# A change to a kernel

A Trainium2 kernel in raw Bass. Each change is traced through the code before it is run; then its result is given, and at the end why.

## The inputs

From the reference program:

~~~python
D_MODEL = 1024
BATCH = 1
SEQ = 256
DEPTH = 1
ATTN_HEADS = 8
ATTN_HEAD_DIM = 64
ATTN_WIDTH = ATTN_HEADS * ATTN_HEAD_DIM
MOBA_BLOCK = 256
MOBA_TOP_K = 3
Q_BLOCK = 128
MLSTM_HEADS = 4
MLSTM_HEAD_DIM = 128
MLSTM_WIDTH = MLSTM_HEADS * MLSTM_HEAD_DIM
MLSTM_CHUNK = 128
CONV_WIDTH = 4
FFN_HIDDEN = -(-8 * D_MODEL // (3 * 256)) * 256
NORM_EPS = 1e-6
IN_SPLITS = (ATTN_WIDTH, ATTN_WIDTH, ATTN_WIDTH,
             MLSTM_WIDTH, MLSTM_WIDTH, MLSTM_WIDTH, MLSTM_WIDTH,
             MLSTM_HEADS, MLSTM_HEADS, D_MODEL, D_MODEL)
IN_WIDTH = sum(IN_SPLITS)
kernel_name = 'hybrid_moba_mlstm_swiglu'
_drawn_inputs = setup_inputs
def setup_inputs(seed: int = 0) -> dict:
    key = jax.random.key(seed)
    ks = jax.random.split(key, 16)
    f32 = jnp.float32
    nrm = lambda k, shp: jax.random.normal(k, shp, f32)
    return {
        'x': nrm(ks[0], (BATCH, SEQ, D_MODEL)),
        'mix_norm_g': 1.0 + 0.02 * nrm(ks[1], (DEPTH, D_MODEL)),
        'w_in': nrm(ks[2], (DEPTH, D_MODEL, IN_WIDTH)) * D_MODEL ** -0.5,
        'conv_qk': nrm(ks[3], (DEPTH, CONV_WIDTH, 2 * MLSTM_WIDTH)) * CONV_WIDTH ** -0.5,
        'b_igate': 0.1 * nrm(ks[4], (DEPTH, MLSTM_HEADS)),
        'b_fgate': jnp.linspace(3.0, 6.0, MLSTM_HEADS, dtype=f32)[None, :] + 0.1 * nrm(ks[5], (DEPTH, MLSTM_HEADS)),
        'mlstm_norm_g': 1.0 + 0.02 * nrm(ks[6], (DEPTH, MLSTM_WIDTH)),
        'w_out_attn': nrm(ks[7], (DEPTH, ATTN_WIDTH, D_MODEL)) * ATTN_WIDTH ** -0.5,
        'w_out_mlstm': nrm(ks[8], (DEPTH, MLSTM_WIDTH, D_MODEL)) * MLSTM_WIDTH ** -0.5,
        'w_o': nrm(ks[9], (DEPTH, D_MODEL, D_MODEL)) * D_MODEL ** -0.5,
        'ffn_norm_g': 1.0 + 0.02 * nrm(ks[10], (DEPTH, D_MODEL)),
        'w_ffn_gate': nrm(ks[11], (DEPTH, D_MODEL, FFN_HIDDEN)) * D_MODEL ** -0.5,
        'w_ffn_up': nrm(ks[12], (DEPTH, D_MODEL, FFN_HIDDEN)) * D_MODEL ** -0.5,
        'w_ffn_down': nrm(ks[13], (DEPTH, FFN_HIDDEN, D_MODEL)) * FFN_HIDDEN ** -0.5,
        'final_norm_g': 1.0 + 0.02 * nrm(ks[14], (D_MODEL,)),
    }
def setup_inputs(seed=0):
    import zlib
    import numpy as np
    out = dict(_drawn_inputs(seed))
    spreads = {}
    factors = {'mix_norm_g': 2.738,
     'b_igate': 64.0,
     'mlstm_norm_g': 5.43,
     'ffn_norm_g': 4.402,
     'final_norm_g': 8.265}
    for name, (base, spread) in spreads.items():
        noise = np.random.default_rng([zlib.crc32(name.encode()), seed]).standard_normal(out[name].shape)
        drawn = base * np.exp(spread * noise) if base else spread * noise
        out[name] = jnp.asarray(drawn.astype(out[name].dtype))
    for name, factor in factors.items():
        out[name] = (out[name] * factor).astype(out[name].dtype)
    return out
~~~

## The kernel

This version passes the check below. Parts that the changes do not touch are left out, as marked.

~~~python
from contextlib import ExitStack
import concourse.bass as bass
from concourse import mybir
ALU = mybir.AluOpType
ACT = mybir.ActivationFunctionType
F32 = mybir.dt.float32
F32R = mybir.dt.float32r
BF16 = mybir.dt.bfloat16
P = 128
S = 256
T = S // P
D = 1024
KT = D // P
H_A, D_A = 8, 64
H_M, D_M = 4, 128
W_A, W_M = H_A * D_A, H_M * D_M
CONV = 4
F = 2816
EPS = 1e-6
MASKED = -1e30
LOWEST = -3.0e38
Q_A, K_A, V_A = 0, W_A, 2 * W_A
Q_M = 3 * W_A
K_M, V_M, O_M = Q_M + W_M, Q_M + 2 * W_M, Q_M + 3 * W_M
I_M = Q_M + 4 * W_M
G_A = I_M + 2 * H_M
G_M = G_A + D
CH = 2048
RAW = 3
RING = 6
BLOCKS = [Q_M, K_M, Q_A, K_A, V_A, V_M, O_M, G_A, G_A + 512, G_M, G_M + 512]
FEATURE_MAJOR = 4
GATES = 7
NB = len(BLOCKS)
C_OUT = 2 * NB
C_WO = C_OUT + 4
C_FFN = C_WO + 4
FG = F // 256
FIRST = 0
HALVES = (slice(0, D // 2), slice(D // 2, D))
WARM = 32
AHEAD = 4
def slot_of(c):
    return c % RING
def build(nc, x, mix_norm_g, w_in, conv_qk, b_igate, b_fgate, mlstm_norm_g, w_out_attn,
          w_out_mlstm, w_o, ffn_norm_g, w_ffn_gate, w_ffn_up, w_ffn_down, final_norm_g, out):
    x_d = x[0].rearrange("(t p) n -> p t n", p=P)
    out_d = out[0].rearrange("(t p) n -> p t n", p=P)
    w_in_k = w_in[0].rearrange("(k p) n -> p k n", p=P)
    wo_k = w_o[0].rearrange("(k p) n -> p k n", p=P)
    woa_k = w_out_attn[0].rearrange("(k p) n -> p k n", p=P)
    wom_k = w_out_mlstm[0].rearrange("(k p) n -> p k n", p=P)
    gate_k = w_ffn_gate[0].rearrange("(k p) n -> p k n", p=P)
    up_k = w_ffn_up[0].rearrange("(k p) n -> p k n", p=P)
    down_k = w_ffn_down[0].rearrange("(k p) n -> p k n", p=P)
    with ExitStack() as ctx:
        def sb(name, shape, dt=F32):
            return ctx.enter_context(nc.sbuf_tensor(name, shape, dt))
        def sem(name):
            return ctx.enter_context(nc.semaphore(name))
        w_raw = sb("w_raw", [P, RAW, CH])
        w_hi = sb("w_hi", [P, RING, CH], F32R)
        w_lo = sb("w_lo", [P, RING, CH], F32R)
        hT_hi = sb("hT_hi", [P, KT, S], F32R)
        hT_lo = sb("hT_lo", [P, KT, S], F32R)
        yT_hi = sb("yT_hi", [P, 8, S], F32R)
        yT_lo = sb("yT_lo", [P, 8, S], F32R)
# ... lines 68 to 76 left out
        ident = sb("ident", [P, P])
# ... lines 78 to 97 left out
        rb_t = region_b[:, :].rearrange("p (t n) -> p t n", t=T)
        qk_m = region_a[:, :].rearrange("p (f n) -> p f n", f=8)
        qk_a = region_b[:, :].rearrange("p (f n) -> p f n", f=8)
        hid = region_a[:, 0:1024].rearrange("p (s n) -> p s n", s=2)
# ... lines 102 to 119 left out
        pp = ctx.enter_context(nc.psum_tensor("pp", [P, 4, 512], F32))
        pa = ctx.enter_context(nc.psum_tensor("pa", [P, 4, 512], F32))
# ... lines 122 to 129 left out
        chunk_loaded = [sem(f"chunk_loaded{s}") for s in range(RAW)]
        hi_ready = sem("hi_ready")
        lo_ready = sem("lo_ready")
        chunk_used = sem("chunk_used")
# ... lines 134 to 153 left out
        hT_lo_set = sem("hT_lo_set")
# ... lines 155 to 195 left out
        m_hi_set = sem("m_hi_set")
        m_lo_set = sem("m_lo_set")
        wo_half = sem("wo_half")
        x2_ready = sem("x2_ready")
        silu_f_done = sem("silu_f_done")
        hid_turned = sem("hid_turned")
        prod_done = sem("prod_done")
        a_hi_set = sem("a_hi_set")
        a_lo_set = sem("a_lo_set")
        ffn_out_done = sem("ffn_out_done")
        x3_ready = sem("x3_ready")
        gained = sem("gained")
        out00_ready, out01_ready, out10_ready, out11_ready = (sem(f"out{n}_ready") for n in ("00", "01", "10", "11"))
# ... lines 209 to 211 left out
        def chunk_source(c):
            if c < C_OUT:
                b, h = divmod(c, 2)
                if b < FEATURE_MAJOR or b >= GATES:
                    return w_in_k[:, :, BLOCKS[b] + 256 * h:BLOCKS[b] + 256 * (h + 1)]
                return w_in_k[:, 4 * h:4 * h + 4, BLOCKS[b]:BLOCKS[b] + 512]
            if c < C_WO:
                n, m = divmod(c - C_OUT, 2)
                return (woa_k, wom_k)[m][:, :, 512 * n:512 * (n + 1)]
            if c < C_FFN:
                h, n = divmod(c - C_WO, 2)
                return wo_k[:, 4 * h:4 * h + 4, 512 * n:512 * (n + 1)]
            return (gate_k, up_k)[c - C_FFN][:, :, 0:256]
        def as_source(ap, src):
            return ap.rearrange("p (k n) -> p k n", n=src.shape[-1])
        @block.sync
        def _(sp):
            def load(c, src):
                if c >= RAW:
                    sp.wait_ge(lo_ready, c - RAW + 1)
                if c == RAW:
                    sp.wait_ge(first_half_lo, 1)
                if c == 0:
                    sp.dma_start(as_source(w_raw[:, 0, 0:CH // 2], src), src[:, 0:4]).then_inc(first_half_loaded, 16)
                    sp.dma_start(as_source(w_raw[:, 0, CH // 2:CH], src), src[:, 4:8]).then_inc(chunk_loaded[0], 16)
                else:
                    sp.dma_start(as_source(w_raw[:, c % RAW, :], src), src).then_inc(chunk_loaded[c % RAW], 16)
            sp.dma_start(x_t[:, 0], x_d[:, 0]).then_inc(x_loaded[0], 16)
            sp.dma_start(x_t[:, 1], x_d[:, 1]).then_inc(x_loaded[1], 16)
            sp.dma_start(gain_mix, mix_norm_g[0:1, :].to_broadcast([P, D])).then_inc(gmix_loaded, 16)
            for c in range(C_FFN + 2):
                load(c, chunk_source(c))
                if c == 0:
                    sp.dma_start(vec_rows[0:4, :], mlstm_norm_g.rearrange("a (h p) -> (a h) p", p=P)).then_inc(vec_loaded, 16)
                    sp.dma_start(vec_rows[4:36, :], conv_qk.rearrange("a j (f p) -> (a j f) p", p=P)).then_inc(vec_loaded, 16)
                    with nc.allow_non_contiguous_dma(reason="four biases"):
                        sp.dma_start(b_if[:, 0:1], b_igate.rearrange("a h -> h a")).then_inc(bif_loaded, 16)
                        sp.dma_start(b_if[:, 1:2], b_fgate.rearrange("a h -> h a")).then_inc(bif_loaded, 16)
                if c == 1:
                    with nc.allow_non_contiguous_dma(reason="eight gate columns"):
                        sp.dma_start(wif_raw, w_in_k[:, :, I_M:I_M + 2 * H_M]).then_inc(wif_loaded, 16)
                if c == 25:
                    sp.wait_ge(prob_turned, H_A // 2)
                    sp.dma_start(x_sb[:, :].rearrange("p (t n) -> p t n", t=T), x_d).then_inc(x_reloaded, 16)
                    sp.wait_ge(pv_done, H_A // 2)
                    sp.dma_start(gain_ffn, ffn_norm_g[0:1, :].to_broadcast([P, D])).then_inc(gain_ffn_loaded, 16)
                    sp.wait_ge(num_done, H_M)
                    sp.dma_start(gain_fin, final_norm_g.rearrange("(a n) -> a n", a=1).to_broadcast([P, D])
                                 ).then_inc(gain_fin_loaded, 16)
            with sp.Fori(0, (FG - 1) // 2) as i:
                for j in range(2):
                    c = C_FFN + 2 + 3 * j
                    srcs = (gate_k[:, :, bass.ds(i * 512 + 256 * (1 + j), 256)],
                            up_k[:, :, bass.ds(i * 512 + 256 * (1 + j), 256)],
                            down_k[:, bass.ds(i * 4 + 2 * j, 2), :])
                    for r, src in enumerate(srcs):
                        slot = (c + r) % RAW
                        sp.wait_ge(lo_ready, i * 6 + (c + r - RAW + 1))
                        n = 1024 if r == 2 else 256
                        sp.dma_start(w_raw[:, slot, :].rearrange("p (k n) -> p k n", n=n), src
                                     ).then_inc(chunk_loaded[slot], 16)
            c = C_FFN + 2 + 3 * (FG - 1)
            load(c, down_k[:, 2 * (FG - 1):2 * FG, :])
            for ready, t, h in ((out00_ready, 0, 0), (out01_ready, 0, 1), (out10_ready, 1, 0)):
                sp.wait_ge(ready, 1)
                sp.dma_start(out_d[:, t, HALVES[h]], rb_t[:, t, HALVES[h]]).then_inc(stored, 16)
            sp.wait_ge(stored, 16 * 4)
        @block.gpsimd
        def _(pool):
            steps = [0]
            def link(ins):
                steps[0] += 1
                ins.then_inc(pool_step, 1)
                pool.wait_ge(pool_step, steps[0])
            def rsqrt(n):
                pool.wait_ge(sumsq_done, 2 * n + 1)
                link(nc.gpsimd.tensor_scalar(meansq[:, n:n + 1], sumsq[:, 2 * n:2 * n + 1], EPS, None, ALU.add))
                pool.wait_ge(sumsq_done, 2 * n + 2)
                link(nc.gpsimd.tensor_tensor(meansq[:, n:n + 1], meansq[:, n:n + 1],
                                             sumsq[:, 2 * n + 1:2 * n + 2], ALU.add))
                nc.gpsimd.tensor_tensor(rstd[:, n:n + 1], meansq[:, n:n + 1], minus_half[:, 0:1],
                                        ALU.pow).then_inc(rstd_done, 1)
            nc.gpsimd.memset(minus_half[:, :], -0.5).then_inc(squares_warm, 1)
            link(nc.gpsimd.memset(ident[:, :], 0.0))
            nc.gpsimd.affine_select(out=ident[:, :], in_=ident[:, :], compare_op=ALU.not_equal, fill=1.0,
                                    base=0, pattern=[[-1, P]], channel_multiplier=1).then_inc(ident_set, 1)
            nc.gpsimd.memset(wif_pad, 0.0).then_inc(wif_zeroed, 1)
            for t in range(T):
                rsqrt(t)
            pool.wait_ge(first_half_hi, 1)
            nc.gpsimd.tensor_tensor(w_lo[:, 0, 0:CH // 2], w_raw[:, 0, 0:CH // 2],
                                    w_hi[:, 0, 0:CH // 2].bitcast(F32), ALU.subtract).then_inc(first_half_lo, 1)
            nc.gpsimd.memset(row_one, 1.0).then_inc(ones_set, 1)
            link(nc.gpsimd.memset(sel, 0.0))
            link(nc.gpsimd.affine_select(out=sel.rearrange("p (h n) -> p h n", h=H_M),
                                    in_=sel.rearrange("p (h n) -> p h n", h=H_M),
                                    compare_op=ALU.not_equal, fill=-1.0, base=0,
                                    pattern=[[-1, H_M], [0, P]], channel_multiplier=1))
            nc.gpsimd.affine_select(out=sel.rearrange("p (h n) -> p h n", h=H_M),
                                    in_=sel.rearrange("p (h n) -> p h n", h=H_M),
                                    compare_op=ALU.not_equal, fill=-1.0, base=-32,
                                    pattern=[[-1, H_M], [0, P]], channel_multiplier=1).then_inc(sel_set, 1)
            link(nc.gpsimd.iota(dist[:, 0:128], pattern=[[1, 128]], base=0, channel_multiplier=-1,
                                allow_small_or_imprecise_dtypes=True))
            link(nc.gpsimd.iota(dist[:, 128:384], pattern=[[1, 256]], base=-128, channel_multiplier=-1,
                                allow_small_or_imprecise_dtypes=True))
            for h in range(H_A):
                slope = 2.0 ** (-8.0 * (h + 1) / H_A)
                ins = nc.gpsimd.tensor_scalar(alibi[:, h, :], dist, slope * D_A ** 0.5, None, ALU.mult)
            link(ins)
            for lo in (0, 256):
                part = alibi[:, :, lo:lo + 128]
                nc.gpsimd.affine_select(out=part, in_=part, compare_op=ALU.is_ge, fill=MASKED, base=0,
                                        pattern=[[0, H_A], [-1, 128]], channel_multiplier=1
                                        ).then_inc(alibi_set, 1)
            pool.wait_ge(w_exp_done, 2 * H_M)
            for lo in (0, 256):
                part = wm[:, :, lo:lo + 128]
                nc.gpsimd.affine_select(out=part, in_=part, compare_op=ALU.is_ge, fill=0.0, base=0,
                                        pattern=[[0, H_M], [1, 128]], channel_multiplier=-1
                                        ).then_inc(w_masked, 1)
            pool.wait_ge(var_set, H_M)
            link(nc.gpsimd.tensor_scalar(lnv[:, :], mv[:, :, 1], EPS, None, ALU.add))
            nc.gpsimd.tensor_tensor(lnr[:, :], lnv[:, :], minus_half[:, :], ALU.pow).then_inc(lnr_set, 1)
            for n in range(2, 6):
                rsqrt(n)
        @block.scalar
        def _(act):
            def split_hi(c):
                act.wait_ge(chunk_loaded[c % RAW], 16 * (c // RAW + 1))
                if c >= RING:
                    act.wait_ge(chunk_used, c - RING + 1)
                nc.scalar.activation(w_hi[:, slot_of(c), :], w_raw[:, c % RAW, :], ACT.Copy).then_inc(hi_ready, 1)
            def square(n, h, wait, value):
                act.wait_ge(wait, value)
                if n:
                    act.wait_ge(sumsq_done, 2 * n + h - 1)
                half = slice(512 * h, 512 * (h + 1))
                nc.scalar.activation(o_sb[:, half], x_t[:, n % 2, half], ACT.Square, scale=D ** -0.5,
                                     accum_out=sumsq[:, 2 * n + h:2 * n + h + 1]).then_inc(sumsq_done, 1)
            def turn_hi(e, t, banks, which=(0, 1)):
                for b in which:
                    act.wait_ge(turned, 2 * e + b + 1)
                    nc.scalar.activation(hT_hi[:, 4 * b:4 * b + 4, t * P:(t + 1) * P],
                                         banks[b].rearrange("p (k n) -> p k n", k=4), ACT.Copy).then_inc(hT_hi_set, 1)
            def tap3(c):
                b, h = divmod(c, 2)
                act.wait_ge(chunk_used, c + 1)
                if c == 0:
                    act.wait_ge(vcol_set, 1)
                for f in range(2):
                    ft = 4 * b + 2 * h + f
                    col = 4 + 3 * 8 + ft
                    ins = nc.scalar.activation(qk_m[:, ft, :], pp[:, 2 * (b % 2) + h, f * S:(f + 1) * S],
                                               ACT.Copy, scale=vcol[:, col:col + 1])
                ins.then_inc(tap3_done, 1)
            def copy_qk(c):
                b, h = divmod(c, 2)
                act.wait_ge(chunk_used, c + 1)
                ft = 4 * (b - 2) + 2 * h
                nc.scalar.activation(qk_a[:, ft:ft + 2, :],
                                     pp[:, 2 * (b % 2) + h, :].rearrange("p (f n) -> p f n", f=2),
                                     ACT.Copy).then_inc(proj_free[b % 2], 1)
            def read_gate(c):
                b, h = divmod(c, 2)
                act.wait_ge(chunk_used, c + 1)
                n = 2 * ((b - GATES) % 2) + h
                nc.scalar.activation((region_a, region_b)[(b - GATES) // 2][:, 512 * n:512 * (n + 1)],
                                     pp[:, 2 * (b % 2) + h, :], ACT.Sigmoid).then_inc(proj_free[b % 2], 1)
            def merged_hi(j):
                act.wait_ge(merged, j + 1)
                nc.scalar.activation(hT_hi[:, 2 * j:2 * j + 2, :], qk_m[:, 2 * j:2 * j + 2, :], ACT.Copy
                                     ).then_inc(m_hi_set, 1)
            def read_block(b, dst, func):
                for t in range(T):
                    if t == 0:
                        act.wait_ge(tile0_done, b - FEATURE_MAJOR + 1)
                    else:
                        act.wait_ge(chunk_used, 2 * b + 2)
                    nc.scalar.activation(dst(t), pp[:, 2 * (b % 2) + t, :], func).then_inc(proj_free[b % 2], 1)
            def softmax_exp(p):
                act.wait_ge(nsmax_set, p + 1)
                for e in range(2):
                    for lo, hi, q in ((0, 128, 0), (128, 384, 1)):
                        n = 4 * p + 2 * e + q
                        part = prob[:, p % 2, e, lo:hi]
                        ins = nc.scalar.activation(part, part, ACT.Exp, bias=nsmax[:, n:n + 1],
                                                   scale=D_A ** -0.5, accum_out=ssum[:, n:n + 1])
                ins.then_inc(exp_done, 1)
            def copy_pT(p):
                act.wait_ge(prob_turned, p + 1)
                if p:
                    act.wait_ge(pv_done, p)
                else:
                    act.wait_ge(m_spread, 1)
                for e in range(2):
                    ins = nc.scalar.activation(pT[:, e, :], pa[:, 2 + e, 0:384], ACT.Copy)
                ins.then_inc(pT_set, 1)
            def ya_hi(p):
                act.wait_ge(pv_done, p + 1)
                nc.scalar.activation(yT_hi[:, p, :], pa[:, 0, 0:S], ACT.Copy).then_inc(ya_hi_set, 1)
# ... lines 413 to 511 left out
            square(3, 0, x2_ready, 3)
            split_hi(C_FFN + 3)
            square(3, 1, x2_ready, 4)
            turn_hi(3, 1, (pp[:, 0, :], pp[:, 1, :]))
            split_hi(C_FFN + 4)
            split_hi(C_FFN + 5)
            act.wait_ge(chunk_used, C_FFN + 1)
            nc.scalar.activation(hid[:, 0, :], pa[:, 2, :], ACT.Silu).then_inc(silu_f_done, 1)
            split_hi(C_FFN + 6)
            act.wait_ge(hid_turned, 1)
            nc.scalar.activation(yT_hi[:, 0:2, :], pa[:, 2, :].rearrange("p (f n) -> p f n", f=2), ACT.Copy
                                 ).then_inc(a_hi_set, 1)
            split_hi(C_FFN + 7)
            def hidden(i, g):
                act.wait_ge(chunk_used, i * 6 + (C_FFN + 3 * g))
                if i is not FIRST:
                    act.wait_ge(a_lo_set, i * 2 + (g - 1))
                nc.scalar.activation(hid[:, g % 2, :], pa[:, g % 2, :], ACT.Silu).then_inc(silu_f_done, 1)
                act.wait_ge(prod_done, i * 2 + g + 1)
                if i is not FIRST:
                    act.wait_ge(chunk_used, i * 6 + (C_FFN + 3 * g - 1))
                nc.scalar.activation(yT_hi[:, 2 * (g % 2):2 * (g % 2) + 2, :],
                                     hid[:, g % 2, :].rearrange("p (f n) -> p f n", f=2), ACT.Copy
                                     ).then_inc(a_hi_set, 1)
            hidden(FIRST, 1)
            with act.Fori(1, (FG - 1) // 2) as i:
                for j in range(2):
                    c = C_FFN + 2 + 3 * j
                    for r in range(3):
                        act.wait_ge(chunk_loaded[(c + r) % RAW], i * 32 + 16 * ((c + r) // RAW + 1))
                        act.wait_ge(chunk_used, i * 6 + (c + r - RING + 1))
                        nc.scalar.activation(w_hi[:, slot_of(c + r), :], w_raw[:, (c + r) % RAW, :], ACT.Copy
                                             ).then_inc(hi_ready, 1)
                    hidden(i, j)
            split_hi(C_FFN + 2 + 3 * (FG - 1))
            hidden((FG - 1) // 2, 0)
# ... lines 548 to 559 left out
            act.wait_ge(out11_ready, 1)
            act.dma_start(out_d[:, 1, HALVES[1]], rb_t[:, 1, HALVES[1]]).then_inc(stored, 16)
        @block.vector
        def _(dve):
            steps = [0]
            def link(ins):
                steps[0] += 1
                ins.then_inc(dve_step, 1)
                dve.wait_ge(dve_step, steps[0])
            def split_lo(c):
                dve.wait_ge(hi_ready, c + 1)
                nc.vector.tensor_tensor(w_lo[:, slot_of(c), :], w_raw[:, c % RAW, :],
                                        w_hi[:, slot_of(c), :].bitcast(F32), ALU.subtract).then_inc(lo_ready, 1)
            def turn_lo(e, t, banks):
                for b, bank in enumerate(banks):
                    dve.wait_ge(hT_hi_set, 2 * e + b + 1)
                    part = (slice(None), slice(4 * b, 4 * b + 4), slice(t * P, (t + 1) * P))
                    nc.vector.tensor_tensor(hT_lo[part], bank.rearrange("p (k n) -> p k n", k=4),
                                            hT_hi[part].bitcast(F32), ALU.subtract).then_inc(hT_lo_set, 1)
            def conv(c):
                b, h = divmod(c, 2)
# ... lines 581 to 592 left out
            def score_w(h):
                dve.wait_ge(qk_m_done, h + 1)
                if h == 0:
                    dve.wait_ge(w_masked, 2)
                nc.vector.scalar_tensor_tensor(out=wm[:, h, :], in0=pa[:, h % 2, 0:384], scalar=D_M ** -0.5,
                                               in1=wm[:, h, :], op0=ALU.mult, op1=ALU.mult).then_inc(w_ready, 1)
            def score_max(p):
                dve.wait_ge(alibi_set, 2)
# ... lines 601 to 614 left out
            def prob_scale(p):
                dve.wait_ge(exp_done, p + 1)
                link(nc.vector.reciprocal(sinv[:, 4 * p:4 * p + 4], ssum[:, 4 * p:4 * p + 4]))
                for e in range(2):
                    for lo, hi, q in ((0, 128, 0), (128, 384, 1)):
                        n = 4 * p + 2 * e + q
                        part = prob[:, p % 2, e, lo:hi]
                        ins = nc.vector.tensor_scalar(part, part, sinv[:, n:n + 1], None, ALU.mult)
                ins.then_inc(prob_ready, 1)
            def ya_lo(p):
                dve.wait_ge(ya_hi_set, p + 1)
                nc.vector.tensor_tensor(yT_lo[:, p, :], pa[:, 0, 0:S], yT_hi[:, p, :].bitcast(F32),
                                        ALU.subtract).then_inc(ya_lo_set, 1)
# ... lines 628 to 651 left out
            def merge_attention(n):
                if n == 0:
                    dve.wait_ge(proj_free[0], 10)
                    dve.wait_ge(proj_free[1], 8)
                dve.wait_ge(chunk_used, C_OUT + 2 * n + 1)
                part = region_a[:, 1024 * n:1024 * (n + 1)]
                nc.vector.tensor_tensor(part, (pa, pp)[n][:, 0:2, :].rearrange("p b n -> p (b n)"), part, ALU.mult)
            def merge_mlstm(n):
                dve.wait_ge(chunk_used, C_OUT + 2 * n + 2)
                for b in range(2):
                    part = slice(512 * (2 * n + b), 512 * (2 * n + b + 1))
                    link(nc.vector.tensor_tensor(region_b[:, part], (pa, pp)[n][:, 2 + b, :], region_b[:, part],
                                                 ALU.mult))
                    nc.vector.tensor_tensor(region_a[:, part], region_a[:, part], region_b[:, part], ALU.add
                                            ).then_inc(merged, 1)
            def merged_lo(j):
                dve.wait_ge(m_hi_set, j + 1)
                nc.vector.tensor_tensor(hT_lo[:, 2 * j:2 * j + 2, :], qk_m[:, 2 * j:2 * j + 2, :],
                                        hT_hi[:, 2 * j:2 * j + 2, :].bitcast(F32), ALU.subtract
                                        ).then_inc(m_lo_set, 1)
            def residual(t, n, bank, done, value, ready):
                half = slice(512 * n, 512 * (n + 1))
                dve.wait_ge(done, value)
                nc.vector.tensor_tensor(x_t[:, t, half], bank, x_t[:, t, half], ALU.add).then_inc(ready, 1)
            def norm(n, gain):
                t = n % 2
                dve.wait_ge(rstd_done, n + 1)
                for h in range(2):
                    half = slice(512 * h, 512 * (h + 1))
                    nc.vector.scalar_tensor_tensor(out=rb_t[:, t, half], in0=x_t[:, t, half],
                                                   scalar=rstd[:, n:n + 1], in1=gain[:, half],
                                                   op0=ALU.mult, op1=ALU.mult).then_inc(normed, 1)
# ... lines 684 to 813 left out
            residual(1, 1, pp[:, 3, :], chunk_used, C_WO + 4, x2_ready)
            norm(3, gain_ffn)
            turn_lo(3, 1, (pp[:, 0, :], pp[:, 1, :]))
            split_lo(C_FFN + 3)
            split_lo(C_FFN + 4)
            split_lo(C_FFN + 5)
            dve.wait_ge(silu_f_done, 1)
            dve.wait_ge(chunk_used, C_FFN + 2)
            nc.vector.tensor_tensor(hid[:, 0, :], pa[:, 0, :], hid[:, 0, :], ALU.mult).then_inc(prod_done, 1)
            split_lo(C_FFN + 6)
            dve.wait_ge(a_hi_set, 1)
            nc.vector.tensor_tensor(yT_lo[:, 0:2, :], pa[:, 2, :].rearrange("p (f n) -> p f n", f=2),
                                    yT_hi[:, 0:2, :].bitcast(F32), ALU.subtract).then_inc(a_lo_set, 1)
            split_lo(C_FFN + 7)
            def hidden(i, g):
                dve.wait_ge(silu_f_done, i * 2 + g + 1)
                dve.wait_ge(chunk_used, i * 6 + (C_FFN + 3 * g + 1))
                nc.vector.tensor_tensor(hid[:, g % 2, :], pa[:, 2 + g % 2, :], hid[:, g % 2, :], ALU.mult
                                        ).then_inc(prod_done, 1)
                dve.wait_ge(a_hi_set, i * 2 + g + 1)
                part = (slice(None), slice(2 * (g % 2), 2 * (g % 2) + 2), slice(None))
                nc.vector.tensor_tensor(yT_lo[part], hid[:, g % 2, :].rearrange("p (f n) -> p f n", f=2),
                                        yT_hi[part].bitcast(F32), ALU.subtract).then_inc(a_lo_set, 1)
            hidden(FIRST, 1)
            with dve.Fori(1, (FG - 1) // 2) as i:
                for j in range(2):
                    c = C_FFN + 2 + 3 * j
                    for r in range(3):
                        dve.wait_ge(hi_ready, i * 6 + (c + r + 1))
                        nc.vector.tensor_tensor(w_lo[:, slot_of(c + r), :], w_raw[:, (c + r) % RAW, :],
                                                w_hi[:, slot_of(c + r), :].bitcast(F32), ALU.subtract
                                                ).then_inc(lo_ready, 1)
                    hidden(i, j)
            split_lo(C_FFN + 2 + 3 * (FG - 1))
            hidden((FG - 1) // 2, 0)
            dve.wait_ge(gain_fin_loaded, 16)
            for n in range(2):
                residual(0, n, pp[:, n, :], ffn_out_done, n + 1, x3_ready)
            def out_gain(t, half):
                nc.vector.tensor_tensor(rb_t[:, t, half], x_t[:, t, half], gain_fin[:, half], ALU.mult
                                        ).then_inc(gained, 1)
            def out_norm(t, half, ready):
                dve.wait_ge(rstd_done, 5 + t)
                nc.vector.scalar_tensor_tensor(out=rb_t[:, t, half], in0=x_t[:, t, half],
                                               scalar=rstd[:, 4 + t:5 + t], in1=gain_fin[:, half],
                                               op0=ALU.mult, op1=ALU.mult).then_inc(ready, 1)
            dve.wait_ge(x3_ready, 1)
            out_gain(0, HALVES[0])
# ... lines 862 to 868 left out
        def _(pe):
            mm = nc.tensor.matmul
            def feature_chunk(c, bank):
                s = slot_of(c)
                hi, lo = w_hi[:, s, :], w_lo[:, s, :]
                for f in range(2):
                    o = bank[:, f * S:(f + 1) * S]
                    for k in range(KT):
                        w = slice(k * 256 + f * P, k * 256 + (f + 1) * P)
                        mm(o, hi[:, w], hT_hi[:, k, :], start=(k == 0), stop=False)
                        mm(o, hi[:, w], hT_lo[:, k, :], start=False, stop=False)
                        ins = mm(o, lo[:, w], hT_hi[:, k, :], start=False, stop=(k == KT - 1))
                return ins
            def token_product(o, aT_hi, aT_lo, k, t, w, s, start, stop):
                tok = slice(t * P, (t + 1) * P)
                mm(o, aT_hi[:, k, tok], w_hi[:, s, w], start=start, stop=False)
                mm(o, aT_lo[:, k, tok], w_hi[:, s, w], start=False, stop=False)
                return mm(o, aT_hi[:, k, tok], w_lo[:, s, w], start=False, stop=stop)
            def turn(src, banks, halves=None):
                for b, bank in enumerate(banks):
                    if halves is not None:
                        pe.wait_ge(normed, halves + b + 1)
                    for k in range(4):
                        n = 4 * b + k
                        ins = nc.tensor.transpose(bank[:, k * P:(k + 1) * P], src[:, n * P:(n + 1) * P], ident[:, :])
                    ins.then_inc(turned, 1)
# ... lines 895 to 901 left out
            def gates():
                pe.wait_ge(wif_hi_set, 2)
                pe.wait_ge(wif_lo_set, 1)
                for k in range(KT):
                    mm(pa[0:100, 0, 0:S], wif[:, k, :], hT_hi[:, k, :], start=(k == 0), stop=False)
                    ins = mm(pa[0:100, 0, 0:S], wif[:, k, :], hT_lo[:, k, :], start=False, stop=(k == KT - 1))
                ins.then_inc(gates_done, 1)
# ... lines 909 to 922 left out
            def mlstm_scores(h):
                if h == 0:
                    pe.wait_ge(silu_done, 4)
                    pe.wait_ge(rcol_set, 1)
                if h >= 2:
                    pe.wait_ge(w_ready, h - 1)
                q, k = qk_m[:, h, :], qk_m[:, H_M + h, :]
                mm(pa[:, h % 2, 0:S], k[:, 0:P], q, start=True, stop=True)
                mm(pa[:, h % 2, S:384], k[:, P:S], q[:, P:S], start=True, stop=True).then_inc(qk_m_done, 1)
# ... lines 932 to 945 left out
            def prob_turn(p):
                pe.wait_ge(prob_ready, p + 1)
                pe.wait_ge(scores_read, min(2 * p + 4, H_A))
                if p == 3:
                    pe.wait_ge(pT_set, 3)
                for e in range(2):
                    for n in range(3):
                        ins = nc.tensor.transpose(pa[:, 2 + e, n * P:(n + 1) * P],
                                                  prob[:, p % 2, e, n * P:(n + 1) * P], ident[:, :])
                ins.then_inc(prob_turned, 1)
# ... lines 956 to 968 left out
            def numerators(h):
                if h == 0:
                    pe.wait_ge(w_ready, H_M)
                    pe.wait_ge(v_ml_set, 1)
                    pe.wait_ge(proj_free[1], 4)
                else:
                    pe.wait_ge(num_read, h)
                n = D_M + 1
                mm(pa[:, 1, 0:n], wm[:, h, 0:P], vm[:, 0, h, :], start=True, stop=True)
                mm(pa[:, 1, n:2 * n], wm[:, h, P:S], vm[:, 0, h, :], start=True, stop=False)
                mm(pa[:, 1, n:2 * n], wm[:, h, S:384], vm[:, 1, h, :], start=False, stop=True).then_inc(num_done, 1)
            def ym_turn():
                pe.wait_ge(y_normed, 1)
                pe.wait_ge(pT_set, 4)
                for b in range(2):
                    for f in range(2):
                        for t in range(T):
                            h = 2 * b + f
                            ins = nc.tensor.transpose(pa[:, 2 + b, f * S + t * P:f * S + (t + 1) * P],
                                                      o_t[:, t, h * D_M:(h + 1) * D_M], ident[:, :])
                    ins.then_inc(ym_turned, 1)
# ... lines 990 to 1058 left out
            for n in range(2):
                banks = (pa, pp)[n]
                for m in range(2):
# ... lines 1062 to 1071 left out
                    s = slot_of(c)
                    pe.wait_ge(lo_ready, c + 1)
                    for f in range(4):
                        o = banks[:, 2 * m + f // 2, (f % 2) * S:(f % 2 + 1) * S]
                        for k in range(4):
# ... lines 1077 to 1079 left out
                            ins = mm(o, w_lo[:, s, w], yT_hi[:, 4 * m + k, :], start=False, stop=(k == 3))
                    ins.then_inc(chunk_used, 1)
            for t in range(T):
                for h in range(2):
# ... lines 1084 to 1087 left out
                    for n in range(2):
                        c = C_WO + 2 * h + n
                        pe.wait_ge(lo_ready, c + 1)
                        for k in range(4):
                            ins = token_product((pa, pp)[t][:, 2 + n, :], hT_hi, hT_lo, 4 * h + k, t,
                                                slice(512 * k, 512 * (k + 1)), slot_of(c),
                                                h == 0 and k == 0, h == 1 and k == 3)
                        if t == 1:
                            ins.then_inc(chunk_used, 1)
                        elif h == 1:
                            ins.then_inc(wo_half, 1)
            for t in range(T):
                pe.wait_ge(hT_lo_set, 6 + 2 * t)
                for r in range(2):
                    pe.wait_ge(lo_ready, C_FFN + r + 1)
                    for k in range(KT):
                        ins = token_product(pa[:, 2 - 2 * r, t * 256:(t + 1) * 256], hT_hi, hT_lo, k, t,
                                            slice(256 * k, 256 * (k + 1)), slot_of(C_FFN + r),
                                            k == 0, k == KT - 1)
                        if t == 0 and r == 1 and k == 1:
                            turn(rb_t[:, 1], (pp[:, 0, :], pp[:, 1, :]), 6)
                    if t == 1:
                        ins.then_inc(chunk_used, 1)
            def down(a, s, t, k, start, stop):
                for n in range(2):
                    ins = token_product(pp[:, 2 * t + n, :], yT_hi, yT_lo, 2 * a + k, t,
                                        slice(1024 * k + 512 * n, 1024 * k + 512 * (n + 1)), s, start, stop)
                return ins
            def group(i, g):
                start = i is FIRST and g == 1
                c = C_FFN + 3 * g - 1
                for r in range(2):
                    pe.wait_ge(lo_ready, i * 6 + (c + r + 1))
                    if not start:
                        pe.wait_ge((silu_f_done, prod_done)[r], i * 2 + (g - 1))
                    feature_chunk(c + r, pa[:, 2 * r + g % 2, :]).then_inc(chunk_used, 1)
                    if start and r == 0:
                        pe.wait_ge(prod_done, 1)
                        for f in range(2):
                            for t in range(T):
                                ins = nc.tensor.transpose(
                                    pa[:, 2, f * S + t * P:f * S + (t + 1) * P],
                                    hid[:, 0, t * 256 + f * P:t * 256 + (f + 1) * P], ident[:, :])
                        ins.then_inc(hid_turned, 1)
                pe.wait_ge(lo_ready, i * 6 + (c + 3))
                pe.wait_ge(a_lo_set, i * 2 + g)
                for t in range(T):
                    for k in range(2):
                        ins = down((g - 1) % 2, slot_of(c + 2), t, k, start and k == 0, False)
                ins.then_inc(chunk_used, 1)
            group(FIRST, 1)
            group(FIRST, 2)
            with pe.Fori(1, (FG - 1) // 2) as i:
                group(i, 1)
                group(i, 2)
            c = C_FFN + 2 + 3 * (FG - 1)
            pe.wait_ge(lo_ready, c + 1)
            pe.wait_ge(a_lo_set, FG)
            for t in range(T):
                for n in range(2):
# ... lines 1148 to 1152 left out
_INS = ['x', 'mix_norm_g', 'w_in', 'conv_qk', 'b_igate', 'b_fgate', 'mlstm_norm_g', 'w_out_attn',
        'w_out_mlstm', 'w_o', 'ffn_norm_g', 'w_ffn_gate', 'w_ffn_up', 'w_ffn_down', 'final_norm_g']
def kernel(**inputs):
# ... lines 1156 to 1160 left out
    for name in _INS:
        a = np.ascontiguousarray(inputs[name])
        arrays[f"in_{name}"] = a
        args.append(nc.dram_tensor(f"in_{name}", a.shape, mybir.dt.from_np(a.dtype), kind="ExternalInput").ap())
    args.append(nc.dram_tensor("out_x", (1, S, D), F32, kind="ExternalOutput").ap())
# ... lines 1166 to 1168 left out
~~~

## The check

Each version is built for the chip and then run in the instruction-level simulator with its race detector on. The run must end, and the outputs must be finite and agree with the reference within bounds. A version can fail by a data race, a semaphore race, a deadlock, NaN or inf, wrong values, a read of memory that it has not written, or a refusal by the build. The simulator fills memory that was never written with NaN and refuses most reads of bytes that still belong to an earlier tile.

## Change 1, to the kernel above

~~~diff
--- before.py
+++ after.py
@@ -36,12 +36,17 @@
 C_WO = C_OUT + 4
 C_FFN = C_WO + 4
 FG = F // 256
+LAST = C_FFN + 2 + 3 * (FG - 1)
 FIRST = 0
 HALVES = (slice(0, D // 2), slice(D // 2, D))
 WARM = 32
 AHEAD = 4
 def slot_of(c):
     return c % RING
+def pieces(c):
+    return 2 if c in (C_FFN, C_FFN + 1) or (C_FFN + 1 < c < LAST and (c - C_FFN) % 3 != 1) else 1
+def loaded(c):
+    return 16 * sum(pieces(n) for n in range(c % RAW, c + 1, RAW))
 def build(nc, x, mix_norm_g, w_in, conv_qk, b_igate, b_fgate, mlstm_norm_g, w_out_attn,
           w_out_mlstm, w_o, ffn_norm_g, w_ffn_gate, w_ffn_up, w_ffn_down, final_norm_g, out):
     x_d = x[0].rearrange("(t p) n -> p t n", p=P)
@@ -199,6 +204,7 @@
         x2_ready = sem("x2_ready")
         silu_f_done = sem("silu_f_done")
         hid_turned = sem("hid_turned")
+        first_tokens_done = sem("first_tokens_done")
         prod_done = sem("prod_done")
         a_hi_set = sem("a_hi_set")
         a_lo_set = sem("a_lo_set")
@@ -221,7 +227,7 @@
             if c < C_FFN:
                 h, n = divmod(c - C_WO, 2)
                 return wo_k[:, 4 * h:4 * h + 4, 512 * n:512 * (n + 1)]
-            return (gate_k, up_k)[c - C_FFN][:, :, 0:256]
+            raise ValueError(c)
         def as_source(ap, src):
             return ap.rearrange("p (k n) -> p k n", n=src.shape[-1])
         @block.sync
@@ -239,7 +245,15 @@
             sp.dma_start(x_t[:, 0], x_d[:, 0]).then_inc(x_loaded[0], 16)
             sp.dma_start(x_t[:, 1], x_d[:, 1]).then_inc(x_loaded[1], 16)
             sp.dma_start(gain_mix, mix_norm_g[0:1, :].to_broadcast([P, D])).then_inc(gmix_loaded, 16)
+            def load_pair(slot, half, cols):
+                dst = w_raw[:, slot, :].rearrange("p (k e n) -> p k e n", k=4, e=2)
+                for e, src in enumerate((gate_k, up_k)):
+                    sp.dma_start(dst[:, :, e, :], src[:, 4 * half:4 * half + 4, cols]).then_inc(chunk_loaded[slot], 16)
             for c in range(C_FFN + 2):
+                if c >= C_FFN:
+                    sp.wait_ge(lo_ready, c - RAW + 1)
+                    load_pair(c % RAW, c - C_FFN, slice(0, 256))
+                    continue
                 load(c, chunk_source(c))
                 if c == 0:
                     sp.dma_start(vec_rows[0:4, :], mlstm_norm_g.rearrange("a (h p) -> (a h) p", p=P)).then_inc(vec_loaded, 16)
@@ -261,15 +275,14 @@
             with sp.Fori(0, (FG - 1) // 2) as i:
                 for j in range(2):
                     c = C_FFN + 2 + 3 * j
-                    srcs = (gate_k[:, :, bass.ds(i * 512 + 256 * (1 + j), 256)],
-                            up_k[:, :, bass.ds(i * 512 + 256 * (1 + j), 256)],
-                            down_k[:, bass.ds(i * 4 + 2 * j, 2), :])
-                    for r, src in enumerate(srcs):
+                    for r in range(3):
                         slot = (c + r) % RAW
                         sp.wait_ge(lo_ready, i * 6 + (c + r - RAW + 1))
-                        n = 1024 if r == 2 else 256
-                        sp.dma_start(w_raw[:, slot, :].rearrange("p (k n) -> p k n", n=n), src
-                                     ).then_inc(chunk_loaded[slot], 16)
+                        if r < 2:
+                            load_pair(slot, r, bass.ds(i * 512 + 256 * (1 + j), 256))
+                        else:
+                            sp.dma_start(w_raw[:, slot, :].rearrange("p (k n) -> p k n", n=1024),
+                                         down_k[:, bass.ds(i * 4 + 2 * j, 2), :]).then_inc(chunk_loaded[slot], 16)
             c = C_FFN + 2 + 3 * (FG - 1)
             load(c, down_k[:, 2 * (FG - 1):2 * FG, :])
             for ready, t, h in ((out00_ready, 0, 0), (out01_ready, 0, 1), (out10_ready, 1, 0)):
@@ -338,7 +351,7 @@
         @block.scalar
         def _(act):
             def split_hi(c):
-                act.wait_ge(chunk_loaded[c % RAW], 16 * (c // RAW + 1))
+                act.wait_ge(chunk_loaded[c % RAW], loaded(c))
                 if c >= RING:
                     act.wait_ge(chunk_used, c - RING + 1)
                 nc.scalar.activation(w_hi[:, slot_of(c), :], w_raw[:, c % RAW, :], ACT.Copy).then_inc(hi_ready, 1)
@@ -515,30 +528,31 @@
             turn_hi(3, 1, (pp[:, 0, :], pp[:, 1, :]))
             split_hi(C_FFN + 4)
             split_hi(C_FFN + 5)
-            act.wait_ge(chunk_used, C_FFN + 1)
-            nc.scalar.activation(hid[:, 0, :], pa[:, 2, :], ACT.Silu).then_inc(silu_f_done, 1)
-            split_hi(C_FFN + 6)
-            act.wait_ge(hid_turned, 1)
-            nc.scalar.activation(yT_hi[:, 0:2, :], pa[:, 2, :].rearrange("p (f n) -> p f n", f=2), ACT.Copy
-                                 ).then_inc(a_hi_set, 1)
-            split_hi(C_FFN + 7)
             def hidden(i, g):
-                act.wait_ge(chunk_used, i * 6 + (C_FFN + 3 * g))
-                if i is not FIRST:
-                    act.wait_ge(a_lo_set, i * 2 + (g - 1))
-                nc.scalar.activation(hid[:, g % 2, :], pa[:, g % 2, :], ACT.Silu).then_inc(silu_f_done, 1)
-                act.wait_ge(prod_done, i * 2 + g + 1)
-                if i is not FIRST:
+                for t in range(T):
+                    if t == 0:
+                        act.wait_ge(first_tokens_done, i * 2 + (g + 1))
+                    else:
+                        act.wait_ge(chunk_used, i * 6 + (C_FFN + max(3 * g + 1, 2)))
+                    if not (i is FIRST and g < 2):
+                        act.wait_ge(hid_turned, i * 2 + (g - 1))
+                    nc.scalar.activation(hid[:, g % 2, t * 256:(t + 1) * 256], pa[:, t, 0:256], ACT.Silu
+                                         ).then_inc(silu_f_done, 1)
+                act.wait_ge(hid_turned, i * 2 + (g + 1))
+                if not (i is FIRST and g < 2):
                     act.wait_ge(chunk_used, i * 6 + (C_FFN + 3 * g - 1))
                 nc.scalar.activation(yT_hi[:, 2 * (g % 2):2 * (g % 2) + 2, :],
-                                     hid[:, g % 2, :].rearrange("p (f n) -> p f n", f=2), ACT.Copy
+                                     pa[:, 2 + g % 2, :].rearrange("p (f n) -> p f n", f=2), ACT.Copy
                                      ).then_inc(a_hi_set, 1)
+            hidden(FIRST, 0)
+            split_hi(C_FFN + 6)
+            split_hi(C_FFN + 7)
             hidden(FIRST, 1)
             with act.Fori(1, (FG - 1) // 2) as i:
                 for j in range(2):
                     c = C_FFN + 2 + 3 * j
                     for r in range(3):
-                        act.wait_ge(chunk_loaded[(c + r) % RAW], i * 32 + 16 * ((c + r) // RAW + 1))
+                        act.wait_ge(chunk_loaded[(c + r) % RAW], i * (64, 64, 32)[r] + loaded(c + r))
                         act.wait_ge(chunk_used, i * 6 + (c + r - RING + 1))
                         nc.scalar.activation(w_hi[:, slot_of(c + r), :], w_raw[:, (c + r) % RAW, :], ACT.Copy
                                              ).then_inc(hi_ready, 1)
@@ -817,23 +831,18 @@
             split_lo(C_FFN + 3)
             split_lo(C_FFN + 4)
             split_lo(C_FFN + 5)
-            dve.wait_ge(silu_f_done, 1)
-            dve.wait_ge(chunk_used, C_FFN + 2)
-            nc.vector.tensor_tensor(hid[:, 0, :], pa[:, 0, :], hid[:, 0, :], ALU.mult).then_inc(prod_done, 1)
+            def hidden(i, g):
+                for t in range(T):
+                    dve.wait_ge(silu_f_done, i * 4 + (2 * g + t + 1))
+                    part = hid[:, g % 2, t * 256:(t + 1) * 256]
+                    nc.vector.tensor_tensor(part, pa[:, t, 256:512], part, ALU.mult).then_inc(prod_done, 1)
+                dve.wait_ge(a_hi_set, i * 2 + (g + 1))
+                part = (slice(None), slice(2 * (g % 2), 2 * (g % 2) + 2), slice(None))
+                nc.vector.tensor_tensor(yT_lo[part], pa[:, 2 + g % 2, :].rearrange("p (f n) -> p f n", f=2),
+                                        yT_hi[part].bitcast(F32), ALU.subtract).then_inc(a_lo_set, 1)
+            hidden(FIRST, 0)
             split_lo(C_FFN + 6)
-            dve.wait_ge(a_hi_set, 1)
-            nc.vector.tensor_tensor(yT_lo[:, 0:2, :], pa[:, 2, :].rearrange("p (f n) -> p f n", f=2),
-                                    yT_hi[:, 0:2, :].bitcast(F32), ALU.subtract).then_inc(a_lo_set, 1)
             split_lo(C_FFN + 7)
-            def hidden(i, g):
-                dve.wait_ge(silu_f_done, i * 2 + g + 1)
-                dve.wait_ge(chunk_used, i * 6 + (C_FFN + 3 * g + 1))
-                nc.vector.tensor_tensor(hid[:, g % 2, :], pa[:, 2 + g % 2, :], hid[:, g % 2, :], ALU.mult
-                                        ).then_inc(prod_done, 1)
-                dve.wait_ge(a_hi_set, i * 2 + g + 1)
-                part = (slice(None), slice(2 * (g % 2), 2 * (g % 2) + 2), slice(None))
-                nc.vector.tensor_tensor(yT_lo[part], hid[:, g % 2, :].rearrange("p (f n) -> p f n", f=2),
-                                        yT_hi[part].bitcast(F32), ALU.subtract).then_inc(a_lo_set, 1)
             hidden(FIRST, 1)
             with dve.Fori(1, (FG - 1) // 2) as i:
                 for j in range(2):
@@ -1096,45 +1105,55 @@
                             ins.then_inc(chunk_used, 1)
                         elif h == 1:
                             ins.then_inc(wo_half, 1)
-            for t in range(T):
-                pe.wait_ge(hT_lo_set, 6 + 2 * t)
-                for r in range(2):
-                    pe.wait_ge(lo_ready, C_FFN + r + 1)
-                    for k in range(KT):
-                        ins = token_product(pa[:, 2 - 2 * r, t * 256:(t + 1) * 256], hT_hi, hT_lo, k, t,
-                                            slice(256 * k, 256 * (k + 1)), slot_of(C_FFN + r),
-                                            k == 0, k == KT - 1)
-                        if t == 0 and r == 1 and k == 1:
-                            turn(rb_t[:, 1], (pp[:, 0, :], pp[:, 1, :]), 6)
-                    if t == 1:
-                        ins.then_inc(chunk_used, 1)
             def down(a, s, t, k, start, stop):
                 for n in range(2):
                     ins = token_product(pp[:, 2 * t + n, :], yT_hi, yT_lo, 2 * a + k, t,
                                         slice(1024 * k + 512 * n, 1024 * k + 512 * (n + 1)), s, start, stop)
                 return ins
+            def gate_up(i, g):
+                c = C_FFN + max(3 * g - 1, 0)
+                for t in range(T):
+                    if i is FIRST and g == 0:
+                        pe.wait_ge(hT_lo_set, 6 + 2 * t)
+                    elif not (i is FIRST and g == 1):
+                        pe.wait_ge(prod_done, i * 4 + (2 * g - 1 + t))
+                    else:
+                        pe.wait_ge(prod_done, 1 + t)
+                    for r in range(2):
+                        pe.wait_ge(lo_ready, i * 6 + (c + r + 1))
+                        for k in range(4 * r, 4 * r + 4):
+                            ins = token_product(pa[:, t, :], hT_hi, hT_lo, k, t, slice(512 * (k % 4), 512 * (k % 4 + 1)),
+                                                slot_of(c + r), k == 0, k == KT - 1)
+                            if i is FIRST and g == 0 and t == 0 and k == 4:
+                                turn(rb_t[:, 1], (pp[:, 0, :], pp[:, 1, :]), 6)
+                        if t == 1:
+                            ins.then_inc(chunk_used, 1)
+                    if t == 0:
+                        ins.then_inc(first_tokens_done, 1)
+            def turn_hidden(i, g):
+                pe.wait_ge(prod_done, i * 4 + (2 * g + 2))
+                if not (i is FIRST and g < 2):
+                    pe.wait_ge(a_lo_set, i * 2 + (g - 1))
+                for f in range(2):
+                    for t in range(T):
+                        ins = nc.tensor.transpose(
+                            pa[:, 2 + g % 2, f * S + t * P:f * S + (t + 1) * P],
+                            hid[:, g % 2, t * 256 + f * P:t * 256 + (f + 1) * P], ident[:, :])
+                ins.then_inc(hid_turned, 1)
             def group(i, g):
                 start = i is FIRST and g == 1
                 c = C_FFN + 3 * g - 1
-                for r in range(2):
-                    pe.wait_ge(lo_ready, i * 6 + (c + r + 1))
-                    if not start:
-                        pe.wait_ge((silu_f_done, prod_done)[r], i * 2 + (g - 1))
-                    feature_chunk(c + r, pa[:, 2 * r + g % 2, :]).then_inc(chunk_used, 1)
-                    if start and r == 0:
-                        pe.wait_ge(prod_done, 1)
-                        for f in range(2):
-                            for t in range(T):
-                                ins = nc.tensor.transpose(
-                                    pa[:, 2, f * S + t * P:f * S + (t + 1) * P],
-                                    hid[:, 0, t * 256 + f * P:t * 256 + (f + 1) * P], ident[:, :])
-                        ins.then_inc(hid_turned, 1)
+                gate_up(i, g)
                 pe.wait_ge(lo_ready, i * 6 + (c + 3))
                 pe.wait_ge(a_lo_set, i * 2 + g)
                 for t in range(T):
                     for k in range(2):
                         ins = down((g - 1) % 2, slot_of(c + 2), t, k, start and k == 0, False)
+                    if t == 0:
+                        turn_hidden(i, g)
                 ins.then_inc(chunk_used, 1)
+            gate_up(FIRST, 0)
+            turn_hidden(FIRST, 0)
             group(FIRST, 1)
             group(FIRST, 2)
             with pe.Fori(1, (FG - 1) // 2) as i:
~~~

### Trace

1. The diff, in order.
 - Constants: `LAST`, `pieces` and `loaded` count the DMA pieces per raw slot.
 - A new semaphore, `first_tokens_done`. `chunk_source` now raises for c >= C_FFN.
 - SP: `load_pair` writes a half of gate and a half of up into one `w_raw` slot with two DMAs on `chunk_loaded[slot]`. It is used for chunks 30 and 31 and in the Fori.
 - ACT: `split_hi` and the loop wait on `loaded`. `hidden` reads `pa[:, t, 0:256]` per token half, then waits for a transposed copy in `pa[:, 2 + g % 2]`.
 - DVE: `hidden` multiplies `pa[:, t, 256:512]` into `hid` per t, with `prod_done` twice per group, and takes the low part from the transposed bank.
 - PE: `gate_up`, `turn_hidden` and `group` are restructured. `turn_hidden` stands between the t = 0 and t = 1 halves of `down`.

2. Constants. NB = 11, so C_OUT = 22, C_WO = 26, C_FFN = 30, FG = 11 and LAST = 30 + 2 + 30 = 62. Chunks 30 and 31 are gate/up of group 0. Then 32, 33 are gate/up of group 1 and 34 is down of group 0; 35, 36 and 37 follow likewise, and 62 is the last down.

3. Does `loaded` match the DMAs? `pieces` gives 2 for 30 and 31, 2 for 32 and 33, 1 for 34 and 1 for 62. Slot 0 at c = 30: ten single pieces (0 to 27) plus two, so 192; SP has issued 10 x 16 + 32. Per loop trip, slots 2 and 0 receive two pairs (64) and slot 1 two singles (32), which is `(64, 64, 32)[r]` because c = 32 + 3j puts r = 0 in slot 2. Chunk 62: 10 + 20 + 1 = 31 pieces, 496, and SP issues the same number.

4. Can the two DMAs on one semaphore meet a wait early? The Trainium skill's DMA page warns that a lower count can be filled by mixed completions. The wait here is for the full total of both, and the slot's next DMAs start only behind `lo_ready`. It cannot be met early.

5. Layout. `dst` is (k 4, e 2, n 256), so k occupies 512 columns with gate first and up second. `slice(512 * (k % 4), ...)` into `pa[:, t, :]` gives gate in 0:256 and up in 256:512, one 2 KiB bank. ACT and DVE read those halves. The last column block is 4 x 512 + 512 = 2560 to 2816 = F, in bounds.

6. First PE trip. `gate_up(FIRST, 0)`: c = 30; t = 0 waits `hT_lo_set` 6, `lo_ready` 31 and 32; `first_tokens_done` = 1. The turn into `pp` banks 0 and 1 comes after k = 4. At t = 1, `chunk_used` rises from 30 to 32. ACT `hidden(FIRST, 0)` waits 1, then 30 + max(1, 2) = 32: met. DVE brings `prod_done` to 2, `turn_hidden(FIRST, 0)` waits 2 and fills bank 2, `hid_turned` = 1, then `a_hi_set` 1 and `a_lo_set` 1. It proceeds.

7. Bank sharing on this trip. ACT reads bank 0 while PE writes bank 1; DVE reads bank 0 only after `silu_f_done`; PE rewrites bank t only after `prod_done` 1 + t. Bank 2 is read by ACT, then by DVE after `a_hi_set`. Ordered by those waits.

8. Group 1, `group(FIRST, 1)`: c = 32. Chunks 32 and 33 raise `chunk_used` to 34; ACT `hidden(FIRST, 1)` waits 30 + max(4, 2) = 34 at t = 1: met. `turn_hidden(FIRST, 1)` waits `prod_done` 4: met. The down chunk 34 ends with `chunk_used` = 35. `split_hi` of 36 and 37 needs 31 and 32, already there.

9. Group 2 on PE, `group(FIRST, 2)`: c = 35. `gate_up` waits `prod_done` 2 x 2 - 1 + t = 3, 4: met. `first_tokens_done` = 3. Chunks 35 and 36 raise `chunk_used` to 36 and 37. Then `lo_ready` 38 and `a_lo_set` 2 are met, and the t = 0 half of `down` runs.

10. Next comes `turn_hidden(FIRST, 2)`: `pe.wait_ge(prod_done, i * 4 + (2 * g + 2))` = 6. The increment of chunk 37, `ins.then_inc(chunk_used, 1)` to 38, stands after this call and after the t = 1 half.

11. Who makes `prod_done` 6? Group 2 on ACT and DVE is the loop's first trip, `hidden(i, j)` with i = 1, j = 0. ACT first splits chunks 38, 39 and 40, whose waits are 33, 34 and 35: met. At t = 0 it waits `first_tokens_done` 1 x 2 + 1 = 3 and `hid_turned` 1: met, so `silu_f_done` = 5 and `prod_done` = 5.

12. At t = 1, is ACT's count the one that gate/up of group 2 reaches? The line is `act.wait_ge(chunk_used, i * 6 + (C_FFN + max(3 * g + 1, 2)))` = 6 + 30 + max(1, 2) = 38. Gate and up end at 37; the matching number would be 6 + 30 + 1. The `max` suits only group 0, whose chunks start at 30 rather than 29, yet it applies to every g = 0.

13. The cycle: ACT waits for `chunk_used` 38; PE gives 38 only after `turn_hidden`; that waits for `prod_done` 6; DVE's sixth increment waits for `silu_f_done` 1 x 4 + 0 + 1 + 1 = 6; ACT gives that only after 38. No other printed line raises `chunk_used` at this stage. Nothing depends on timing.

14. The remaining places, briefly. PE's own `max(3 * g - 1, 0)` is called with g = 0 only for FIRST, so it is harmless. `hid` slot 0 is rewritten only after `hid_turned`. The transposes write and read fp32. The left-out tail lines are never reached.

15. Weighing. The piece counts, the layout and the bank hand-offs of the first two groups hold. The wait for 38 is off by one and closes a cycle on every schedule at group 2, before any output is stored. The forecast is a hang, with ACT, DVE and PE waiting on each other.

Verdict before the run: it deadlocks (chance of passing: 3 in 100).

### Result

The version deadlocked.

~~~text
DeadlockException: Deadlock detected!
simulate(): machine quiescent with 7 timeline(s) still parked — deadlock:
  Core 0: PE waits for DVE, DVE waits for ACT, ACT waits for PE.
  The program has branches, so an instruction said to be still to come may never run.
  Core 0: PE is stuck at I-2918 (EventSemaphore, just before kernel.py:1139): prod_done (Sem185) is 5 and must be >= 6. DVE I-1133 (TensorTensor, kernel.py:838) adds 1 on each pass of its loop, and DVE is stuck in that loop at I-1137; 5 more instructions would add to it.
  Core 0: DVE is stuck at I-1137 (TensorTensor, kernel.py:838): silu_f_done (Sem182) is 5 and must be >= 6. ACT I-635 (Activation, kernel.py:539) adds 1 on each pass of its loop, and ACT is stuck in that loop at I-639; 5 more instructions would add to it.
  Core 0: ACT is stuck at I-639 (EventSemaphore, just before kernel.py:539): chunk_used (Sem114) is 37 and must be >= 38. PE I-2934 (Matmult, kernel.py:895) would add 1, but comes 16 instructions after I-2918, where PE is stuck; 6 more instructions would add to it.
  Core 0: PL is stuck at I-283 (TensorScalarPtr, kernel.py:301): sumsq_done (Sem124) is 8 and must be >= 9. ACT I-690 (Activation, kernel.py:363) would add 1, but comes 31 instructions after I-639, where ACT is stuck; 3 more instructions would add to it.
  Core 0: SP is stuck at I-3189 (FusedRegOps, just before kernel.py:251): lo_ready (Sem113) is 41 and must be >= 42. DVE I-1119 (TensorTensor, kernel.py:852) adds 1 on each pass of its loop, and DVE is stuck in that loop at I-1137; 6 more instructions would add to it.
~~~

## Trying a fix

Step 12 already found this fault. ACT at kernel.py:539 needs `chunk_used` 38, but gate and up leave it at 37, so `silu_f_done` and `prod_done` stay at 5 instead of 6. The floor of 2 must apply only to `FIRST` with `g == 0`.

~~~diff
--- before.py
+++ after.py
@@ -534,5 +534,5 @@
                         act.wait_ge(first_tokens_done, i * 2 + (g + 1))
                     else:
-                        act.wait_ge(chunk_used, i * 6 + (C_FFN + max(3 * g + 1, 2)))
+                        act.wait_ge(chunk_used, i * 6 + (C_FFN + (2 if i is FIRST and g == 0 else 3 * g + 1)))
                     if not (i is FIRST and g < 2):
                         act.wait_ge(hid_turned, i * 2 + (g - 1))
~~~

Group 0 still waits for 32 and group 1 for 34; groups 2, 4, 6, 8 and 10 now wait for 37, 43, 49, 55 and 61, exactly their second gate/up increments, which stand before `turn_hidden`. The recounted ring, bank and `hid` waits hold through chunk 62, and the last turn needs `prod_done` 22, which `hidden((FG - 1) // 2, 0)` supplies. What remains is a fault hidden in the loop or the left-out tail, which seems unlikely. Chance of passing: 90 in 100.

The patched version passed the check.

The run confirms, in the simulator, that the new count ends the deadlock and that the loop and tail hid no second fault; the patched version was not run on a chip. The patch cures the fault: `act.wait_ge` still covers gate and up of each group. It adds no order and gives up nothing. The `max` in PE's `gate_up` needs no mending, since g is 0 there only for `FIRST`.

## Why change 1 failed

The deciding rule comes from the code: a wait must not need an increment that stands behind a result which the waiter gives only after that wait. The kernel before the change waited with plain `C_FFN + 3 * g` and had no `turn_hidden` inside the down product.

A chip would very likely hang too (not run), since these are ordinary semaphore waits and the Trainium skill's page on hangs names unsatisfiable waits as a cause.

The trace in hindsight. The forecast was right. Step 12 decided it, with step 10 for the place of the increment and step 13 for the cycle. The message's `lo_ready` 41 agrees with step 11, since chunks 38, 39 and 40 were split before ACT stopped. The pass of the patched version bears out, for the simulator, the piece counts, the layout and the bank hand-offs in steps 3 to 9.

To carry over. When a special case for the first group is written as a `max` inside a function that a runtime loop also calls, evaluate it for the loop's first trip with the same g, and see whether the producer's next increment stands behind the waiter's own output.
